# A change to a kernel

A Trainium2 kernel in raw Bass. Each change is traced through the code before it is run; then its result is given, and at the end why.

## The inputs

From the reference program:

~~~python
D_MODEL = 1024
BATCH = 1
SEQ = 512
DEPTH = 1
A_HEADS = 4
A_HEAD_DIM = 128
IDX_HEADS = 8
IDX_DIM = 64
TOPK_MAX = 256
B_HEADS = 4
B_KEY_DIM = 128
B_VAL_DIM = 128
B_CHUNK = 64
C_HEADS = 4
C_Q_RANK = 384
C_KV_RANK = 256
C_NOPE = 128
C_ROPE = 64
C_V = 128
ROPE_THETA = 10000.0
REL_BUCKETS = 32
REL_MAX_DIST = 128
D_FF = -(-8 * D_MODEL // (3 * 256)) * 256
QBLOCK = 128
EPS = 1e-6
N_BRANCH = 3
NEG_BIG = -1e30
LB_FLOOR = 1e-30
A_WIDTH = A_HEADS * A_HEAD_DIM
B_WIDTH = B_HEADS * B_VAL_DIM
C_WIDTH = C_HEADS * C_V
IN_SPLITS = (A_HEADS * A_HEAD_DIM, A_HEAD_DIM, A_HEAD_DIM,
             IDX_HEADS * IDX_DIM, IDX_DIM, IDX_HEADS,
             B_HEADS * B_KEY_DIM, B_HEADS * B_KEY_DIM,
             B_HEADS * B_VAL_DIM, B_HEADS * B_VAL_DIM,
             C_Q_RANK, C_KV_RANK, C_ROPE,
             N_BRANCH * D_MODEL)
IN_COLS = sum(IN_SPLITS)
ATTN_WIDTH = 512
N_HEADS = 8
HEAD_DIM = 64
N_KV_GROUPS = 2
HEADS_PER_GROUP = N_HEADS // N_KV_GROUPS
def setup_inputs(seed=0):
    out = dict(first_inputs(seed))
    for name, value in second_inputs(seed + 1).items():
        if name != "x":
            out[name + "_2"] = value
    return out
def setup_inputs(seed=0):
    import zlib
    import numpy as np
    out = dict(_drawn_inputs(seed))
    spreads = {}
    factors = {'mla_q_norm': 8.0,
     'mla_kv_norm': 8.0,
     'hgrn_out_norm': 8.0,
     'attn_norm': 4.16,
     'ffn_norm': 5.251,
     'final_norm': 2.828,
     'b_ada_2': 8.0,
     'norm_g_2': 8.0,
     'q_norm_g_2': 8.0,
     'k_cmp_norm_g_2': 8.0,
     'k_slc_norm_g_2': 8.0,
     'k_win_norm_g_2': 8.0,
     'cmp_pos_k_2': 8.0,
     'cmp_pos_v_2': 8.0,
     'cmp_w1_k_2': 5.345,
     'cmp_w2_k_2': 5.165,
     'ssm_a_re_2': 64.0,
     'ssm_a_im_2': 64.0,
     'ssm_log_dt_2': 64.0,
     'ssm_b_re_2': 64.0,
     'ssm_b_im_2': 64.0,
     'ssm_c_re_2': 64.0,
     'ssm_c_im_2': 64.0,
     'glu_w_2': 3.237,
     'glu_b_2': 180.244}
    for name, (base, spread) in spreads.items():
        noise = np.random.default_rng([zlib.crc32(name.encode()), seed]).standard_normal(out[name].shape)
        drawn = base * np.exp(spread * noise) if base else spread * noise
        out[name] = __import__('jax').numpy.asarray(drawn.astype(out[name].dtype))
    for name, factor in factors.items():
        out[name] = (out[name] * factor).astype(out[name].dtype)
    return out
~~~

## The kernel

This version passes the check below. Parts that the changes do not touch are left out, as marked.

~~~python
import itertools
import math
import numpy as np
import concourse.bass as bass
from concourse import mybir
F32 = mybir.dt.float32
I32 = mybir.dt.int32
BF16 = mybir.dt.bfloat16
F32R = mybir.dt.float32r
ALU = mybir.AluOpType
ACT = mybir.ActivationFunctionType
AX = mybir.AxisListType
P = 128
T = 512
NT = T // P
D = 1024
KD = D // P
# ... lines 18 to 22 left out
FF = 2816
NFF = FF // P
# ... lines 25 to 34 left out
TURN_CHUNKS = ("up_", "ff_", "dow", "wou")
# ... lines 36 to 115 left out
    at = {n: i for i, (n, _) in enumerate(plan())}
# ... lines 117 to 119 left out
    for tag, tiles in (("proj1", PROJ1), ("proj1b", PROJ1B)):
# ... lines 121 to 198 left out
    at, out = 0, {}
# ... lines 200 to 203 left out
class Tally:
    def __init__(self, known):
        self.count, self.known, self.named = {}, known, {}
    def up(self, sem, name=None, by=1):
        n = self.count[sem.name] = self.count.get(sem.name, 0) + by
        if name is not None:
            assert name not in self.named, name
            self.named[name] = n
        return n
    def at(self, name):
        return self.known[name] if self.known is not None else 1
def two_blocks_kernel(nc, wstream, ssm, xT, consts, small, pos_row, pos_col, pos_key, outT, known):
    tally = Tally(known)
    up, at = tally.up, tally.at
    base = {}
    def sb(name, cols, dt=F32):
        base[name] = -(-nc.sbuf_base // 32) * 32
        return nc.alloc_sbuf_tensor(name, [P, cols], dt)
    def rounded(name, cols):
        return nc.alloc_sbuf_tensor_at(f"{name}_r", [P, cols], F32R, offset=base[name])
# ... lines 224 to 226 left out
    tiles = sb("tiles", 22 * T)
    rows = sb("rows", 24 * P)
    wide = sb("wide", 5760)
    work = sb("work", 4608)
# ... lines 231 to 233 left out
    sml = sb("sml", sum(SMALL.values()))
    chosen = sb("chosen", NT * (NT + 1) // 2 * P, BF16)
    prow = sb("prow", T, I32)
    pcol = sb("pcol", NT, I32)
    pkey = sb("pkey", P, I32)
# ... lines 239 to 245 stand in the diff
    ROW = rows[:, 0:NT * 712].rearrange("p (n c) -> p n c", n=NT)
    coff, _ = offsets(CONST)
    soff, _ = offsets(SMALL)
    def con(name):
        a, b = coff[name]
# ... lines 251 to 256 left out
    S = [nc.alloc_psum_tensor(f"score{i}", [P, T], F32) for i in range(2)]
    U = [nc.alloc_psum_tensor(f"turn{i}", [P, T], F32) for i in range(2)]
    O = [nc.alloc_psum_tensor("sum0", [P, T], F32)]
    def part(t, a, n, **shape):
        v = t[:, a:a + n]
        return v.rearrange("p (k t) -> p k t", **shape) if shape else v
    REC_E = [part(work, 0, T), part(work, T, T)]
    REC_QK = [part(work, 2 * T, T), part(work, 3 * T, T)]
    REC_QX, REC_KX, REC_AT = part(work, 4 * T, T), part(work, 5 * T, T), part(work, 6 * T, T)
    REC_X = part(work, 7 * T, 6 * P)
# ... lines 267 to 273 left out
    CQT, CKVT = part(work, 0, 1536, k=3), part(work, 1536, 1024, k=2)
    QPET, KPET = part(work, 2560, 1024, k=2), part(work, 3584, T)
    BIAS = part(wide, 0, 5120, k=4)
    INDEX = [None] + [part(work, n * T, (n + 1) * P) for n in range(1, NT)]
    REL = [part(work, 6 * T + 8 * z, 8).bitcast(BF16) for z in range(3)]
    KEYSTEP = part(work, 6 * T + 64, P)
    def STEPS(g, cols):
        return part(work, 2 * T + g % 8 * P, P).bitcast(BF16)[:, 0:cols]
    BIAS_PARTS = [(0, (0, 1)), (0, (2, 3)), (1, (1, 2)), (1, (3,)), (2, (2, 3)), (3, (3,))]
    LOGITS = [part(work, 4 * T, T), part(work, 5 * T, T)]
    def upto(n):
# ... lines 285 to 291 stand in the diff
    GATE = [part(work, (6 + b) * T, T) for b in range(3)]
    SILU_C, MOD, GAIN2, POSB = stat[:, 192:200], stat[:, 200:224], stat[:, 224:232], stat[:, 232:240]
    R2 = part(wide, 0, NT * 1048, k=NT)
    KT2 = part(rows, 0, 4 * T, k=4)
    def HID(kv):
        return part(rows, 2048 + 128 * (kv == "v"), P, k=2)
    def HROW(kv):
        return part(work, 2 * T + 256 * (kv == "v"), 256)
    CB = part(work, 4 * T, 32 * 2 * NCMP, k=32)
    KC2, VCMP, KCT = part(rows, 2304, 256, k=2), part(rows, 2560, 128), part(rows, 2688, 64)
    CMP_P = part(probs, 0, 4 * NCMP)
    ATT = part(work, 0, 4 * T, k=NT)
    def K2(i):
        return part(work, 4 * T + i * T, T, k=NT)
    GB = [part(wide, 4712 + 32 * z, 32, k=NT) for z in range(3)]
    KCRAW = part(work, 0, P)
    GLUB = stat[:, 236:240]
    SSM_W = tiles[:, 14 * T:18 * T]
    BB = [SSM_W[:, 1024 * z:1024 * z + 512].rearrange("p (c n) -> p c n", c=4) for z in range(2)]
    CC = [SSM_W[:, 1024 * z + 512:1024 * z + 1024].rearrange("p (k t) -> p k t", k=16) for z in range(2)]
    def SSM(name, j=0):
        name = name + str(j % 2) if name in ("sr", "si", "sin", "cos", "br", "bi") else name
        i = ["t1", "t2", "wr", "wi", "sr0", "sr1", "si0", "si1", "turns", "sin0", "sin1", "cos0", "cos1",
             "br0", "br1", "bi0", "bi1"].index(name)
        return part(work, i * T, T) if i < 9 else part(rows, (i - 9) * T, T) if i < 15 else TL[:, i + 3, :]
    SC = {n: stat[:, 240 + 16 * i:256 + 16 * i] for i, n in enumerate(
# ... lines 318 to 322 left out
    gemm_full, gemm_done = sem("gemm_full"), sem("gemm_done")
    score_full, score_done = sem("score_full"), sem("score_done")
    turn_full, turn_done = sem("turn_full"), sem("turn_done")
    sum_full, sum_done = sem("sum_full"), sem("sum_done")
    steps_used = sem("steps_used")
    act_step, dve_step, pool_step = sem("act_step"), sem("dve_step"), sem("pool_step")
    ssm_in, stored = sem("ssm_in"), sem("stored")
    chunks = plan()
    chunk_at = {n: i for i, (n, _) in enumerate(chunks)}
# ... lines 332 to 337 stand in the diff
        def _(sp):
            sp.dma_start(cst[:, :], consts).then_inc(const_in, 16)
            sp.dma_start(sml[:, :], small).then_inc(small_in, 16)
            sp.dma_start(x_sb[:, :], xT).then_inc(x_in, 16)
            sp.dma_start(prow[:, :], pos_row).then_inc(small_in, 16)
            sp.dma_start(pcol[:, :], pos_col).then_inc(small_in, 16)
            sp.dma_start(pkey[:, :], pos_key).then_inc(small_in, 16)
            for i, (name, cols) in enumerate(chunks):
                if name == "proj2_0":
                    sp.wait_ge(turn_full, at("used down_7"))
# ... lines 348 to 354 stand in the diff
            sp.dma_start(outT, x_sb[:, :]).then_inc(stored, 16)
            sp.wait_ge(stored, 16)
        @block.tensor
        def _(pe):
            seen, sums = set(), [0]
            def have(name):
                if name not in seen:
                    seen.add(name)
                    i = chunk_at[name]
                    pe.wait_ge(slot_in[i % SLOTS], 16 * (i // SLOTS + 1))
                return chunk(name)
            def gemm_bank():
                n = tally.count.get("gemm_full", 0)
# ... lines 368 to 370 left out
            def score_bank():
                n = tally.count.get("score_full", 0)
# ... lines 373 to 375 left out
            def turn_bank():
                n = tally.count.get("turn_full", 0)
                if n >= 2:
                    pe.wait_ge(turn_done, n - 1)
                return U[n % 2]
            def sum_bank():
                n = sums[0]
                sums[0] += 1
                if n >= 1:
                    pe.wait_ge(sum_done, n)
                return O[0]
            def product(out, pairs):
# ... lines 388 to 398 stand in the diff
                return mm
            def feature_units(tag, tiles_, acts, to_turn=False):
                full = turn_full if to_turn else gemm_full
                for i, c in enumerate(by_threes(tiles_)):
                    w = have(f"{tag}_{i}").rearrange("p (c k n) -> p c k n", c=len(c), k=KD)
                    for e in range(len(c)):
                        b = turn_bank() if to_turn else gemm_bank()
                        mm = product(b[:, :], [(w[:, e, k, :], acts(k)) for k in range(KD)])
                        mm.then_inc(full, 1)
                        up(full)
                        if e == len(c) - 1:
                            tally.named[f"used {tag}_{i}"] = tally.count[full.name]
                        yield
            def row_units(chunk_name, cols, acts, kt=KD):
                w = have(chunk_name).rearrange("p (k n) -> p k n", k=kt)
                for n in range(NT):
                    b = gemm_bank()
                    mm = product(b[:, 0:cols], [(acts[:, k, n * P:(n + 1) * P], w[:, k, :]) for k in range(kt)])
                    mm.then_inc(gemm_full, 1)
                    up(gemm_full, f"full {chunk_name} {n}")
# ... lines 419 to 421 left out
            def feature_tiles(*a, **k):
                for _ in feature_units(*a, **k):
                    pass
# ... lines 425 to 427 left out
            def square_sums(name, src):
                pe.wait_ge(dve_step, at(f"squares {name}"))
                b = gemm_bank()
                product(b[:, :], [(ones, src[:, k, :]) for k in range(KD)]).then_inc(gemm_full, 1)
                up(gemm_full, f"full sums {name}")
            def turn(name, blocks, ready):
                b = turn_bank()
                pe.wait_ge(*ready)
                for src, r, dst in blocks:
                    mm = pe.transpose(b[0:src.shape[1], dst:dst + r], src, ident[0:r, 0:r])
                mm.then_inc(turn_full, 1)
                up(turn_full, f"full turn {name}")
            def attention(name, heads, query, key, value, width, before, turn_o=True):
                items = [(n, h) for n in range(NT) for h in range(heads)]
                last = len(items)
                for i in range(last + 3):
# ... lines 444 to 455 left out
                    if 1 <= i <= last:
# ... lines 457 to 462 left out
                        mm.then_inc(turn_full, 1)
                        up(turn_full, f"full {name} turn {i - 1}")
                    if 2 <= i <= last + 1:
# ... lines 466 to 468 left out
                        pe.wait_ge(turn_done, at(f"{name} probsT {i - 2}"))
# ... lines 470 to 480 left out
            def rows_out(name, cols, acts, w, kt, used):
                for n in range(NT):
                    b = gemm_bank()
                    product(b[:, 0:cols], [(acts(k)[:, n * P:(n + 1) * P], w(k)) for k in range(kt)]).then_inc(gemm_full, 1)
# ... lines 485 to 487 left out
            pe.wait_ge(dve_step, at("normed attn"))
            feature_tiles("proj1", PROJ1, lambda k: H[:, k, :])
            row_tiles("rows1_av", 200, H)
            pe.wait_ge(gemm_done, at("have ik"))
# ... lines 492 to 501 left out
            for h in range(4):
                q, k = TL[:, 9 + h, :], TL[:, h, :]
                pe.wait_ge(gemm_done, at("have bg"))
                pe.wait_ge(dve_step, at("keys rec"))
                def blocks(name, pairs, ready):
                    b = turn_bank()
                    pe.wait_ge(dve_step, at(ready))
                    for j, (l, r) in enumerate(pairs):
                        mm = pe.matmul(b[:, j * P:(j + 1) * P], l, r, start=True, stop=True)
                    mm.then_inc(turn_full, 1)
# ... lines 512 to 522 left out
                pe.wait_ge(turn_done, at(f"rec weights {h}"))
# ... lines 524 to 534 left out
            pe.wait_ge(turn_done, at("ckvT"))
            w = have("qb").rearrange("p (k n) -> p k n", k=3)
            for j in range(4):
                b = gemm_bank()
                product(b[:, :], [(w[:, k, j * P:(j + 1) * P], CQT[:, k, :]) for k in range(3)]).then_inc(gemm_full, 1)
# ... lines 540 to 543 left out
            for j in range(4):
                b = gemm_bank()
                product(b[:, :], [(w2[:, k, j * P:(j + 1) * P], CKVT[:, k, :]) for k in range(2)]).then_inc(gemm_full, 1)
# ... lines 547 to 552 left out
            pe.wait_ge(turn_done, at("qpeT"))
            pe.wait_ge(gemm_done, at("have vc"))
            def half(t, h):
                return t[64 * (h % 2):64 * (h % 2) + 64]
            attention("mla", 4, lambda h: [TL[:, 5 + h, :], half(QPET[:, h // 2, :], h)],
                      lambda h: [TL[:, h, :], half(KPET, h)],
                      lambda h, j: VC[:, j, h * P:(h + 1) * P], P, lambda n: None)
            pe.wait_ge(dve_step, at("increments"))
            for c_, (key, queries) in enumerate(BIAS_PARTS):
                banks = [turn_bank()]
                if len(queries) == 2:
                    n_ = tally.count["turn_full"] + 1
                    pe.wait_ge(turn_done, n_ - 1)
                    banks.append(U[n_ % 2])
                for g in range(32):
                    pe.wait_ge(dve_step, at(f"steps {c_} {g}"))
                    for e, b in enumerate(banks):
# ... lines 570 to 572 left out
                        if g == 31:
                            mm.then_inc(turn_full, 1)
                            up(turn_full)
                    if g < 31:
                        mm.then_inc(steps_used, 1)
                        up(steps_used, f"bias {c_} {g}")
# ... lines 579 to 589 stand in the diff
                if j == 0:
                    pe.wait_ge(turn_done, at("dsa oT 3"))
                for b_ in range(3):
                    b = turn_bank()
                    product(b[:, :], [(w[:, j % 2, b_, k, :], TL[:, branch[b_] + k, :]) for k in range(4)]).then_inc(turn_full, 1)
# ... lines 595 to 624 stand in the diff
                product(b[0:1, 0:384].rearrange("p (c n) -> p c n", c=3),
                        [(SILU_C[:, k:k + 1], w[:, :, k, :]) for k in range(KD)]).then_inc(gemm_full, 1)
                up(gemm_full, f"used ada_{i}")
            square_sums("final", H)
            for i in range(24):
                if i == 0:
                    b = turn_bank()
                    pe.wait_ge(gemm_done, at("have mod"))
                mm = pe.transpose(b[:, i:i + 1], MODROW[0:1, i * P:(i + 1) * P], ident[0:1, 0:1])
            mm.then_inc(turn_full, 1)
            up(turn_full)
            square_sums("block2", H)
            pe.wait_ge(dve_step, at("normed block2"))
            units = itertools.chain(feature_units("proj2", PROJ2, lambda k: H[:, k, :]), row_units("rows2_q0", 384, H),
                                    row_units("rows2_q1", 384, H), row_units("rows2_w", 280, H))
# ... lines 640 to 642 left out
            for j in range(17):
                if j < 16:
                    if j == 0:
                        pe.wait_ge(gemm_done, at("have u"))
                    r = slice(32 * (j % 4), 32 * (j % 4) + 32)
                    for z in range(2):
                        b = gemm_bank()
                        pe.matmul(b[:, :], BB[z][r, j // 4, :], TL[r, 2 + j // 4, :], start=True, stop=True)\
                            .then_inc(gemm_full, 1)
# ... lines 652 to 668 left out
            for j in range(4):
                b = gemm_bank()
                product(b[:, :], [(w[:, k, j * P:(j + 1) * P], TL[:, 2 + k, :]) for k in range(4)]).then_inc(gemm_full, 1)
                up(gemm_full)
            tally.named["used glu"] = tally.count["gemm_full"]
            pe.wait_ge(gemm_done, at("have zs"))
            for kv, tile in (("k", 0), ("v", 1)):
# ... lines 676 to 679 left out
                product(b[0:2 * NCMP, 0:256], [(CB[:, lo + l, :], w[:, l, :]) for w, lo, n in parts for l in range(n)])\
                    .then_inc(gemm_full, 1)
# ... lines 682 to 687 left out
            for kv in "kv":
                b = gemm_bank()
                pe.wait_ge(turn_done, at(f"hidden T {kv}"))
# ... lines 691 to 693 left out
                mm.then_inc(gemm_full, 1)
# ... lines 695 to 702 left out
            pe.wait_ge(turn_done, at("kT 3"))
# ... lines 704 to 713 left out
            for i in range(8):
# ... lines 715 to 720 left out
                mm.then_inc(turn_full, 1)
# ... lines 722 to 724 left out
                pe.wait_ge(turn_done, at(f"cmp probsT {i}"))
# ... lines 726 to 741 left out
            pe.wait_ge(turn_done, at("attn T 3"))
            feature_tiles("wout2", range(8), lambda k: TL[:, 6 + k, :], to_turn=True)
        @block.scalar
        def _(act):
            def step(ins, name=None, sem_=act_step):
                n = up(sem_, name)
                ins.then_inc(sem_, 1)
                act.wait_ge(sem_, n)
            drained = [0]
            def drain(fills, out, name=None, func=ACT.Identity, bias=0.0, scale=1.0, cols=T, rows_=P, src=None):
                n = drained[0]
                drained[0] += 1
                act.wait_ge(gemm_full, n + 1)
                b = G[n % 3][0:rows_, 0:cols] if src is None else src(G[n % 3])
                step(act.activation(out, b, func, bias=bias, scale=scale), name, gemm_done)
            def attention_exp(name, heads, logits=None):
                for i in range(NT * heads):
# ... lines 759 to 761 left out
                    if i >= 2:
                        act.wait_ge(turn_full, at(f"full {name} turn {i - 2}"))
                    if h == 0 and n >= 2:
                        act.wait_ge(sum_done, at(f"{name} o {n - 2}"))
                    src = S[(at(f"full {name} score {i}") - 1) % 2][:, 0:cols] if logits is None else logits(i, cols)
                    step(act.activation(probs[:, i % 2 * T:i % 2 * T + cols], src, ACT.Exp,
# ... lines 768 to 777 stand in the diff
            act.wait_ge(const_in, 16)
            act.wait_ge(small_in, 64)
            sums_out("attn")
            dest = {"iq": 0, "ik": 4, "bf": 5, "bq": 9, "aq": 13, "ak": 17, "bg": 18}
            scales = {"bq": P ** -0.5, "aq": P ** -0.5, "bg": 0.5}
            def project(tiles_, names=()):
                for n, i in tiles_:
                    drain(1, TL[:, dest[n] + i, :], f"tile {n} {i}", scale=scales.get(n, 1.0))
            project(PROJ1)
            for n in range(NT):
                drain(1, ROW[:, n, 0:200], "have ik" if n == NT - 1 else None, cols=200)
            for i in range(24):
                n = 1 + i // 8
                act.wait_ge(score_full, at(f"full index {i}"))
                if i >= 2:
                    act.wait_ge(dve_step, at(f"index added {i - 2}"))
                step(act.activation(probs[:, i % 2 * T:i % 2 * T + (n + 1) * P], S[i % 2][:, 0:(n + 1) * P], ACT.Relu),
                     f"index relu {i}", score_done)
# ... lines 796 to 798 left out
            for n in range(NT):
                k = drained[0]
                drained[0] += 1
                act.wait_ge(gemm_full, k + 1)
                step(act.activation(ROW[:, n, 584:712], G[k % 3][:, 0:128], ACT.Identity))
                step(act.activation(CKV[:, n, :], G[k % 3][:, 128:384], ACT.Identity), None, gemm_done)
            for n in range(NT):
                drain(1, CQ[:, n, :], "have bg" if n == NT - 1 else None, cols=384)
# ... lines 807 to 819 left out
            step(act.activation(w0, tiles[:, 18 * T:22 * T], ACT.Tanh), "rec gate")
            for h in range(4):
                bt = TL[:, 5 + h, :]
# ... lines 823 to 828 left out
            for j in range(4):
                drain(1, TL[:, 5 + j, :], scale=MLA_SCALE)
            for n in range(NT):
                drain(1, QPE[:, n, :], "have qpe" if n == NT - 1 else None, scale=MLA_SCALE, cols=256)
            for j in range(4):
                drain(1, TL[:, j, :])
            for n in range(NT):
                drain(1, VC[:, n, :], "have vc" if n == NT - 1 else None)
            act.wait_ge(dve_step, at("angles"))
            step(act.activation(trig[:, P:2 * P], trig[:, 0:P], ACT.Sin))
            step(act.activation(trig[:, 0:P], trig[:, 0:P], ACT.Abs))
# ... lines 840 to 858 stand in the diff
                k = drained[0]
                drained[0] += 1
                act.wait_ge(gemm_full, k + 1)
# ... lines 862 to 870 stand in the diff
            sums_out("block2")
            scale2 = {"za": 0.5, "zs": 0.25}
            dest2 = {"kcr": 0, "vcr": 1, "u": 2, "za": 6, "zs": 10}
            def drains2():
                for n, i in PROJ2:
                    drain(1, TL[:, dest2[n] + i, :], f"have {n}" if i == 3 else f"have {n} {i}", scale=scale2.get(n, 1.0))
                    yield
                for a_, c_ in ((0, 384), (384, 384), (768, 280)):
                    for n in range(NT):
                        drain(1, R2[:, n, a_:a_ + c_], "have rows2" if (a_, n) == (768, NT - 1) else None, cols=c_)
# ... lines 881 to 907 left out
            for j in range(4):
                drain(1, part(work, (4 + j) * T, T), f"glu {j}", func=ACT.Tanh, scale=0.5, bias=GLUB[:, j:j + 1])
            act.wait_ge(dve_step, at("ssm out"))
            for kv in "kv":
                drain(1, HROW(kv)[0:2 * NCMP, :], f"hidden {kv}", func=ACT.Gelu_apprx_tanh, cols=256, rows_=2 * NCMP)
            drain(1, KCRAW[0:NCMP, :], "have kc", cols=P, rows_=NCMP)
            drain(1, VCMP[0:NCMP, :], "have vcmp", cols=P, rows_=NCMP)
# ... lines 915 to 917 left out
            for i in range(8):
                n, e = divmod(i, 2)
                act.wait_ge(score_full, at(f"full cmp {i}"))
                if i >= 1:
                    act.wait_ge(turn_done, at(f"cmp probsT {i - 1}"))
                step(act.activation(CMP_P, S[(at(f"full cmp {i}") - 1) % 2][:, 0:4 * NCMP], ACT.Identity),
# ... lines 924 to 930 left out
            step(act.activation(w2t, tiles[:, 6 * T:10 * T], ACT.Tanh), "tanh za")
        @block.vector
        def _(dve):
            def step(ins, name=None, sem_=dve_step):
                n = up(sem_, name)
                ins.then_inc(sem_, 1)
                dve.wait_ge(sem_, n)
            turned = [0]
# ... lines 939 to 944 stand in the diff
                dve.wait_ge(act_step, at(f"root {name}"))
                step(dve.reciprocal(y, y))
                step(dve.tensor_tensor(z, y, y, ALU.mult))
                step(dve.tensor_tensor(z, z, a, ALU.mult))
                step(dve.tensor_scalar(z, z, -0.5, 1.5, ALU.mult, ALU.add))
                step(dve.tensor_tensor(y, y, z, ALU.mult), f"rstd {name}")
                for k in range(KD):
# ... lines 952 to 955 left out
                    if heads is not None and k >= 2:
                        split(f"{name} {k - 2}", out[:, k - 2, :], heads[:, k - 2, :], H_REST[:, k - 2, :])
                if heads is not None:
                    for k in (KD - 2, KD - 1):
                        split(f"{name} {k}", out[:, k, :], heads[:, k, :], H_REST[:, k, :])
# ... lines 961 to 968 left out
            def take_turn(name, dst, scalar=None, cols=T, rows_=P, view=None, eng=None):
                n = turned[0]
                turned[0] += 1
                dve.wait_ge(turn_full, n + 1)
                src = U[n % 2][0:rows_, 0:cols]
                if view is not None:
                    src = view(src)
# ... lines 976 to 980 left out
            def attention_max(name, heads, finish, take_o=None, logits=None):
                items = [(n, h) for n in range(NT) for h in range(heads)]
                last = len(items)
                for i in range(last + 3):
                    if i < last:
# ... lines 986 to 988 left out
                        src = S[(at(f"full {name} score {i}") - 1) % 2][:, 0:cols]
                        if i >= 2:
                            dve.wait_ge(score_done, at(f"{name} probs {i - 2}"))
                        if logits is not None:
                            src = logits(i, n, h, src)
# ... lines 994 to 1017 left out
            def probs_over_sums(name, dst, heads, gate=None):
                def finish(n):
                    last = (n + 1) * heads - 1
                    dve.wait_ge(score_done, at(f"{name} probs {last}"))
# ... lines 1022 to 1025 left out
                    dve.wait_ge(sum_full, at(f"{name} summed {last}"))
# ... lines 1027 to 1029 left out
                    if gate is None:
                        if n:
                            dve.wait_ge(turn_full, at(f"full turn {name} o {n - 1}"))
# ... lines 1033 to 1049 left out
            for i in range(24):
                n, h = 1 + i // 8, i % 8
                r, iw = probs[:, i % 2 * T:i % 2 * T + (n + 1) * P], ROW[:, n, 128 + h:129 + h]
                dve.wait_ge(score_done, at(f"index relu {i}"))
# ... lines 1054 to 1067 left out
            dve.wait_ge(gemm_done, at("have bg"))
# ... lines 1069 to 1083 left out
            for h in range(4):
# ... lines 1085 to 1097 left out
                def take_level(l):
                    m = turned[0]
                    turned[0] += 1
                    dve.wait_ge(turn_full, m + 1)
# ... lines 1102 to 1138 left out
            for n in range(NT):
                m = turned[0]
                turned[0] += 1
                dve.wait_ge(turn_full, m + 1)
# ... lines 1143 to 1175 left out
            dve.wait_ge(gemm_done, at("have qpe"))
# ... lines 1177 to 1188 left out
            inc, rest = stat[:, 64:80], stat[:, 80:96]
            tt(inc, sm("rel"), sm("rel_before"), ALU.subtract)
            for z in range(3):
                step(dve.tensor_copy(REL[z], inc), "increments" if z == 2 else None)
                step(dve.tensor_copy(rest, REL[z]))
                tt(inc, inc, rest, ALU.subtract)
            ts(KEYSTEP, pkey[:, :], con("least"), None, ALU.add)
            for c_, (key, queries) in enumerate(BIAS_PARTS):
# ... lines 1197 to 1202 left out
                for n in queries:
                    m = turned[0]
                    turned[0] += 1
                    dve.wait_ge(turn_full, m + 1)
                    lo = upto(n) + key * P
                    step(dve.tensor_tensor(BIAS[:, :, lo:lo + P], U[m % 2][:, :].rearrange("p (s h) -> p h s", h=4),
                                           chosen[:, lo:lo + P].unsqueeze(1).broadcast_to([P, 4, P]), ALU.add), None, turn_done)
            def biased(i, n, h, src):
                out = LOGITS[i % 2][:, 0:(n + 1) * P]
                tt(out, src, BIAS[:, h, upto(n):upto(n + 1)], ALU.add)
# ... lines 1213 to 1218 stand in the diff
                    dve.wait_ge(gemm_done, at(f"gate {j} {b_}"))
                    m = turned[0]
                    turned[0] += 1
                    dve.wait_ge(turn_full, m + 1)
                    stt(m1 if b_ else m0, GATE[b_], 1.0, U[m % 2][:, :], ALU.add, ALU.mult, None, turn_done)
                    if b_ == 1:
# ... lines 1225 to 1245 stand in the diff
                dve.wait_ge(gemm_done, at(f"ff gate {j}"))
                stt(a, a, 1.0, hb, ALU.add, ALU.mult)
                m = turned[0]
                turned[0] += 1
                dve.wait_ge(turn_full, m + 1)
# ... lines 1251 to 1259 stand in the diff
            m = turned[0]
            turned[0] += 1
            dve.wait_ge(turn_full, m + 1)
            step(dve.tensor_tensor(MOD, U[m % 2][:, 0:24], sm("b_ada"), ALU.add), None, turn_done)
            stt(GAIN2, MOD[:, 8:16], 1.0, sm("g_2"), ALU.add, ALU.mult)
            rms_scale("block2", lambda k: GAIN2[:, k:k + 1], H, shift=lambda k: MOD[:, k:k + 1])
# ... lines 1266 to 1318 left out
            for j in range(16):
# ... lines 1320 to 1324 left out
                t1, t2, wr, wi, br, bi_, sr, si = [SSM(n, j) for n in ("t1", "t2", "wr", "wi", "br", "bi", "sr", "si")]
# ... lines 1326 to 1353 left out
            dve.wait_ge(gemm_done, at("have zs"))
            step(dve.memset(CB, 0.0))
            for i, kv in enumerate("kv"):
                if i:
                    dve.wait_ge(gemm_done, at("hidden k"))
                pos = sm(f"pos_{kv}")
                for g in range(2):
                    r = slice(64 * g, 64 * g + 64)
                    src = TL[r, i, :].rearrange("p (n l) -> p l n", l=16)
# ... lines 1363 to 1368 left out
            dve.wait_ge(gemm_done, at("have vcmp"))
# ... lines 1370 to 1381 left out
            dve.wait_ge(gemm_done, at("have rows2"))
# ... lines 1383 to 1451 left out
            for n in range(NT):
                m = turned[0]
                turned[0] += 1
                dve.wait_ge(turn_full, m + 1)
# ... lines 1456 to 1462 left out
            def step(ins, name=None):
                n = up(pool_step, name)
                ins.then_inc(pool_step, 1)
                pool.wait_ge(pool_step, n)
# ... lines 1467 to 1503 left out
~~~

## The check

Each version is built for the chip and then run in the instruction-level simulator with its race detector on. The run must end, and the outputs must be finite and agree with the reference within bounds. A version can fail by a data race, a semaphore race, a deadlock, NaN or inf, wrong values, a read of memory that it has not written, or a refusal by the build. The simulator fills memory that was never written with NaN and refuses most reads of bytes that still belong to an earlier tile.

## Change 1, to the kernel above

~~~diff
--- before.py
+++ after.py
@@ -239,7 +239,7 @@
     stat = sb("stat", 512)
     trig = sb("trig", 2 * NT * 32)
     ring_r, h_r, wide_r = rounded("ring", SLOTS * CHUNK), rounded("h_sb", KD * T), rounded("wide", 5760)
-    rows_r, work_r = rounded("rows", 24 * P), rounded("work", 4608)
+    rows_r, work_r, tiles_r = rounded("rows", 24 * P), rounded("work", 4608), rounded("tiles", 22 * T)
     X = x_sb[:, :].rearrange("p (k t) -> p k t", k=KD)
     H = h_sb[:, :].rearrange("p (k t) -> p k t", k=KD)
     TL = tiles[:, :].rearrange("p (k t) -> p k t", k=22)
@@ -285,7 +285,19 @@
         return n * (n + 1) // 2 * P
     H_HEAD = part(wide_r, 0, KD * T, k=KD)
     H_REST = h_r[:, :].rearrange("p (k t) -> p k t", k=KD)
-    FF_HEAD = [part(rows_r, 0, 2 * KD * P), part(work_r, 4 * T, 2 * KD * P)]
+    HEADS = [[part(rows_r, z * KD * P, KD * P) for z in range(3)],
+             [part(wide_r, 8 * T, KD * P), part(work_r, 4 * T, KD * P), part(work_r, 2 * T, KD * P)]]
+    HIDDEN_HEAD = [part(work_r, (6 + z) * T, T) for z in range(3)] + [part(wide_r, 10 * T, T)]
+    HIDDEN_HEAD += [H_HEAD[:, k, :] for k in range(KD)] + [H_REST[:, k, :] for k in range(KD)]
+    HIDDEN_HEAD += [part(work_r, z * T, T) for z in range(2)]
+    TL_REST = tiles_r[:, :].rearrange("p (k t) -> p k t", k=22)
+    SPLIT = [f"gate_{j}" for j in range(8)] + [f"wout_{i}" for i in range(3)] + [f"ff_{j}" for j in range(NFF)] + \
+            [f"down_{j}" for j in range(8)]
+    def head_of(name, q, n=1):
+        return HEADS[(SPLIT.index(name) + 1) % 2][q // KD][:, q % KD * P:(q % KD + n) * P]
+    def parts_of(name):
+        cols = chunks[chunk_at[name]][1]
+        return [(z, c, min(KD * P, cols - c)) for z, c in enumerate(range(0, cols, KD * P))]
     SIDE = [2, 1, 1] * 5 + [2]
     MODROW = rows
     MIX = [0, 1, 2, 3, 4, 18, 19, 20]
@@ -332,6 +344,8 @@
     def chunk(name, t=ring):
         i = chunk_at[name]
         return t[:, (i % SLOTS) * CHUNK:(i % SLOTS) * CHUNK + chunks[i][1]]
+    def used(name):
+        return turn_full if name[:3] in TURN_CHUNKS else gemm_full, at(f"used {name}")
     block = nc.Block()
     with block:
         @block.sync
@@ -348,7 +362,7 @@
                     sp.dma_start(SSM_W, ssm).then_inc(ssm_in, 16)
                 if i >= SLOTS:
                     last = chunks[i - SLOTS][0]
-                    sp.wait_ge(turn_full if last[:3] in TURN_CHUNKS else gemm_full, at(f"used {last}"))
+                    sp.wait_ge(*used(last))
                 sp.dma_start(ring[:, (i % SLOTS) * CHUNK:(i % SLOTS) * CHUNK + cols],
                              wstream[i, :, 0:cols]).then_inc(slot_in[i % SLOTS], 16)
             sp.wait_ge(dve_step, at("out ready"))
@@ -388,11 +402,15 @@
                 for i, (l, r) in enumerate(pairs):
                     mm = pe.matmul(out, l, r, start=(i == 0), stop=(i == len(pairs) - 1))
                 return mm
-            def split_product(out, weights, acts, ready=()):
-                last = len(weights) - 1
-                for k, ((wh, wr), (ah, ar)) in enumerate(zip(weights, acts)):
+            def split_product(out, name, q0, acts, ready=None):
+                last = len(acts) - 1
+                for k, (ah, ar) in enumerate(acts):
+                    q = q0 + k
+                    if q % KD == 0:
+                        pe.wait_ge(dve_step, at(f"split {name} {q // KD}"))
                     if ready:
                         pe.wait_ge(dve_step, at(ready[k]))
+                    wh, wr = head_of(name, q), chunk(name, ring_r)[:, q * P:(q + 1) * P]
                     pe.matmul(out, wh, ah, start=(k == 0), stop=False)
                     pe.matmul(out, wh, ar, start=False, stop=False)
                     mm = pe.matmul(out, wr, ah, start=False, stop=(k == last))
@@ -579,11 +597,12 @@
             attention("dsa", 4, lambda h: [TL[:, 13 + h, :]], lambda h: [TL[:, 17, :]],
                       lambda h, j: ROW[:, j, 0:128], P, lambda n: None)
             branch = {0: 13, 1: 9, 2: 5}
+            acts = [(H_HEAD[:, k, :], H_REST[:, k, :]) for k in range(KD)]
             for j in range(8):
-                w = have(f"gate_{j}").rearrange("p (b k n) -> p b k n", b=3, k=KD)
                 for b_ in range(3):
                     b = gemm_bank()
-                    product(b[:, :], [(w[:, b_, k, :], H[:, k, :]) for k in range(KD)]).then_inc(gemm_full, 1)
+                    split_product(b[:, :], f"gate_{j}", b_ * KD, acts,
+                                  None if j or b_ else [f"split attn {k}" for k in range(KD)]).then_inc(gemm_full, 1)
                     up(gemm_full)
                 tally.named[f"used gate_{j}"] = tally.count["gemm_full"]
                 w = have(f"up_{j // 2}").rearrange("p (e b k n) -> p e b k n", e=2, b=3, k=4)
@@ -595,30 +614,32 @@
                     up(turn_full)
                 if j % 2:
                     tally.named[f"used up_{j // 2}"] = tally.count["turn_full"]
-            pe.wait_ge(dve_step, at("mixed"))
-            feature_tiles("wout", range(8), lambda k: TL[:, MIX[k], :], to_turn=True)
+            mixed = [(H_HEAD[:, k, :], TL_REST[:, MIX[k], :]) for k in range(KD)]
+            for j in range(8):
+                b = turn_bank()
+                split_product(b[:, :], f"wout_{j // 3}", j % 3 * KD, mixed,
+                              None if j else [f"split mixed {k}" for k in range(KD)]).then_inc(turn_full, 1)
+                up(turn_full)
+                if j % 3 == 2 or j == 7:
+                    tally.named[f"used wout_{j // 3}"] = tally.count["turn_full"]
             square_sums("ffn", H)
-            acts = [(H_HEAD[:, k, :], H_REST[:, k, :]) for k in range(KD)]
             for j in range(NFF):
-                pe.wait_ge(dve_step, at(f"split ff_{j}"))
-                head = FF_HEAD[j % 2].rearrange("p (b k n) -> p b k n", b=2, k=KD)
-                rest = chunk(f"ff_{j}", ring_r).rearrange("p (b k n) -> p b k n", b=2, k=KD)
                 b = gemm_bank()
-                split_product(b[:, :], [(head[:, 0, k, :], rest[:, 0, k, :]) for k in range(KD)], acts,
-                              () if j else [f"split ffn {k}" for k in range(KD)]).then_inc(gemm_full, 1)
+                split_product(b[:, :], f"ff_{j}", 0, acts,
+                              None if j else [f"split ffn {k}" for k in range(KD)]).then_inc(gemm_full, 1)
                 up(gemm_full)
                 b = turn_bank()
-                split_product(b[:, :], [(head[:, 1, k, :], rest[:, 1, k, :]) for k in range(KD)], acts).then_inc(turn_full, 1)
+                split_product(b[:, :], f"ff_{j}", KD, acts).then_inc(turn_full, 1)
                 up(turn_full)
                 tally.named[f"used ff_{j}"] = tally.count["turn_full"]
-            pe.wait_ge(dve_step, at("silu c"))
-            pe.wait_ge(turn_done, at("ff hidden"))
+            hidden = [(HIDDEN_HEAD[k], TL_REST[:, k, :]) for k in range(NFF)]
             for j in range(8):
-                w = have(f"down_{j}").rearrange("p (k n) -> p k n", k=NFF)
                 b = turn_bank()
-                product(b[:, :], [(w[:, k, :], TL[:, k, :]) for k in range(NFF)]).then_inc(turn_full, 1)
+                split_product(b[:, :], f"down_{j}", 0, hidden,
+                              None if j else [f"split hidden {k}" for k in range(NFF)]).then_inc(turn_full, 1)
                 up(turn_full)
                 tally.named[f"used down_{j}"] = tally.count["turn_full"]
+            pe.wait_ge(dve_step, at("silu c"))
             for i in range(8):
                 b = gemm_bank()
                 w = have(f"ada_{i}").rearrange("p (c k n) -> p c k n", c=3, k=KD)
@@ -768,10 +789,16 @@
                                         bias=stat[:, 8 + i % 2:9 + i % 2], scale=1.0,
                                         accum_out=stat[:, 16 + (n % 2) * 8 + h:17 + (n % 2) * 8 + h]),
                          f"{name} probs {i}", score_done)
-            def weights_head(name, dst):
-                i = chunk_at[name]
+            def weights_head(name):
+                i, n = chunk_at[name], SPLIT.index(name)
                 act.wait_ge(slot_in[i % SLOTS], 16 * (i // SLOTS + 1))
-                step(act.activation(dst, chunk(name), ACT.Identity), f"head {name}")
+                if n >= 2:
+                    act.wait_ge(*used(SPLIT[n - 2]))
+                for z, c, cols in parts_of(name):
+                    step(act.activation(head_of(name, z * KD, cols // P), chunk(name)[:, c:c + cols], ACT.Identity),
+                         f"head {name} {z}")
+            def head(name, dst, src):
+                step(act.activation(dst, src, ACT.Identity), f"head {name}")
             def sums_out(name):
                 drain(1, work[:, 0:T], f"mean {name}", bias=con("misc")[:, 1:2], scale=1.0 / D)
                 step(act.activation(work[:, T:2 * T], work[:, 0:T], ACT.Sqrt), f"root {name}")
@@ -840,19 +867,29 @@
             step(act.activation(trig[:, 0:P], trig[:, 0:P], ACT.Sin, bias=con("misc")[:, 2:3], scale=-1.0), "trig")
             attention_exp("mla", 4)
             attention_exp("dsa", 4, lambda i, cols: LOGITS[i % 2][:, 0:cols])
+            act.wait_ge(dve_step, at("dsa done"))
+            for k in range(KD):
+                head(f"attn {k}", H_HEAD[:, k, :], H[:, k, :])
+                if k == 1:
+                    weights_head("gate_0")
+            weights_head("gate_1")
             for j in range(8):
                 for b_ in range(3):
-                    if j >= 1 or b_ == 0:
-                        act.wait_ge(dve_step, at(f"mixed {j - 1}") if j else at("dsa done"))
+                    if j >= 1:
+                        act.wait_ge(dve_step, at(f"mixed {j - 1}"))
                     drain(1, GATE[b_], f"gate {j} {b_}", func=ACT.Tanh, scale=0.5)
+                if j < 7:
+                    weights_head(SPLIT[j + 2])
+            for k in range(KD):
+                act.wait_ge(dve_step, at(f"mixed {k}"))
+                head(f"mixed {k}", H_HEAD[:, k, :], TL[:, MIX[k], :])
+            for name in ("wout_1", "wout_2", "ff_0", "ff_1"):
+                weights_head(name)
             step(act.activation(SILU_C, sm("c2"), ACT.Tanh, scale=0.5), "tanh c")
-            act.wait_ge(dve_step, at("mixed"))
-            for j in range(2):
-                weights_head(f"ff_{j}", FF_HEAD[j])
             sums_out("ffn")
             for k in range(KD):
                 act.wait_ge(dve_step, at(f"normed ffn {k}"))
-                step(act.activation(H_HEAD[:, k, :], H[:, k, :], ACT.Identity), f"head ffn {k}")
+                head(f"ffn {k}", H_HEAD[:, k, :], H[:, k, :])
             for j in range(NFF):
                 if j >= 2:
                     act.wait_ge(turn_done, at(f"ff {j - 2}"))
@@ -862,9 +899,16 @@
                 step(act.activation(part(work, j % 2 * T, T), G[k % 3][:, :], ACT.Tanh, scale=0.5))
                 step(act.activation(part(work, (2 + j % 2) * T, T), G[k % 3][:, :], ACT.Identity, scale=0.5),
                      f"ff gate {j}", gemm_done)
-                if j + 2 < NFF:
-                    act.wait_ge(turn_full, at(f"used ff_{j}"))
-                    weights_head(f"ff_{j + 2}", FF_HEAD[j % 2])
+                if j + 1 < NFF:
+                    weights_head(SPLIT[SPLIT.index(f"ff_{j}") + 2])
+                if 2 <= j < 6:
+                    head(f"hidden {j - 2}", HIDDEN_HEAD[j - 2], TL[:, j - 2, :])
+            act.wait_ge(*used(f"ff_{NFF - 1}"))
+            for k in range(4, NFF):
+                act.wait_ge(turn_done, at(f"ff {k}"))
+                head(f"hidden {k}", HIDDEN_HEAD[k], TL[:, k, :])
+            for j in range(1, 8):
+                weights_head(f"down_{j}")
             for i in range(8):
                 drain(1, MODROW[0:1, 384 * i:384 * i + 384], "have mod" if i == 7 else None, cols=384, rows_=1)
             sums_out("final")
@@ -939,6 +983,11 @@
             def split(name, x, head, rest):
                 dve.wait_ge(act_step, at(f"head {name}"))
                 tt(rest, x, head.bitcast(F32), ALU.subtract, f"split {name}")
+            def weights_split(name, only=(0, 1, 2)):
+                for z, c, cols in parts_of(name):
+                    if z in only:
+                        split(f"{name} {z}", chunk(name)[:, c:c + cols], head_of(name, z * KD, cols // P),
+                              chunk(name, ring_r)[:, c:c + cols])
             def rms_scale(name, gain, out, source=X, shift=None, heads=None):
                 a, y, z = work[:, 0:T], work[:, T:2 * T], work[:, 2 * T:3 * T]
                 dve.wait_ge(gemm_done, at(f"mean {name}"))
@@ -1213,6 +1262,12 @@
                 return out
             attention_max("dsa", 4, probs_over_sums("dsa", lambda n: work[:, 0:T], 4), o_to_tiles("dsa", 13), biased)
             step(dve.memset(stat[:, 60:61], 0.0), "dsa done")
+            for k in range(KD):
+                split(f"attn {k}", H[:, k, :], H_HEAD[:, k, :], H_REST[:, k, :])
+                if k == 1:
+                    weights_split("gate_0", (0,))
+            weights_split("gate_0", (1, 2))
+            weights_split("gate_1")
             for j in range(8):
                 m0, m1 = part(work, 0, T), part(work, T, T)
                 for b_ in range(3):
@@ -1225,21 +1280,25 @@
                         tt(m0, m0, m1, ALU.add)
                     if b_ == 2:
                         tt(TL[:, MIX[j], :], m0, m1, ALU.add, f"mixed {j}")
-            step(dve.memset(stat[:, 60:61], 0.0), "mixed")
-            def add_to_x(scalar):
+                if j < 7:
+                    weights_split(SPLIT[j + 2])
+            for k in range(KD):
+                split(f"mixed {k}", TL[:, MIX[k], :], H_HEAD[:, k, :], TL_REST[:, MIX[k], :])
+            weights_split("wout_1")
+            def add_to_x(scalar, after=None):
                 for j in range(8):
                     m = turned[0]
                     turned[0] += 1
                     dve.wait_ge(turn_full, m + 1)
                     stt(X[:, j, :], U[m % 2][:, :], scalar(j), X[:, j, :], ALU.mult, ALU.add, None, turn_done)
+                    if after and j in after:
+                        weights_split(after[j])
             dve.wait_ge(act_step, at("tanh c"))
             stt(SILU_C, SILU_C, 1.0, sm("c2"), ALU.add, ALU.mult)
             ts(GLUB, sm("glu_b"), 0.5, None, ALU.mult)
             ts(SILU_C, SILU_C, 0.5, None, ALU.mult, name="silu c")
-            add_to_x(lambda j: 0.5)
+            add_to_x(lambda j: 0.5, {2: "wout_2", 5: "ff_0", 7: "ff_1"})
             squares("ffn")
-            for j in range(2):
-                split(f"ff_{j}", chunk(f"ff_{j}"), FF_HEAD[j], chunk(f"ff_{j}", ring_r))
             rms_scale("ffn", lambda k: sm("g_ffn")[:, k:k + 1], H, heads=H_HEAD)
             for j in range(NFF):
                 a, hb = part(work, j % 2 * T, T), part(work, (2 + j % 2) * T, T)
@@ -1251,9 +1310,14 @@
                 step(dve.tensor_tensor(TL[:, j, :], a, U[m % 2][:, :], ALU.mult), f"ff {j}", turn_done)
                 if j == NFF - 1:
                     tally.named["ff hidden"] = tally.named[f"ff {j}"]
-                if j + 2 < NFF:
-                    split(f"ff_{j + 2}", chunk(f"ff_{j + 2}"), FF_HEAD[j % 2], chunk(f"ff_{j + 2}", ring_r))
-            add_to_x(lambda j: 1.0)
+                if j + 1 < NFF:
+                    weights_split(SPLIT[SPLIT.index(f"ff_{j}") + 2])
+                if 3 <= j < 7:
+                    split(f"hidden {j - 3}", TL[:, j - 3, :], HIDDEN_HEAD[j - 3], TL_REST[:, j - 3, :])
+            for k in range(4, NFF):
+                split(f"hidden {k}", TL[:, k, :], HIDDEN_HEAD[k], TL_REST[:, k, :])
+            weights_split("down_1")
+            add_to_x(lambda j: 1.0, {j: f"down_{j + 2}" for j in range(6)})
             squares("final")
             rms_scale("final", lambda k: sm("g_final")[:, k:k + 1], X)
             squares("block2")
~~~

### Trace

1. The diff in order.
- `tiles_r`: an F32R alias over `tiles`, no new bytes.
- `HEADS`, `HIDDEN_HEAD`, `TL_REST`, `SPLIT`, `head_of`, `parts_of`: head buffers in `rows`, `wide`, `work`, `h_sb`, plus a 41-name chunk order.
- `used(name)`: semaphore and count at which a chunk is free. The sync queue now calls it.
- PE `split_product`: takes a chunk name and waits on `split {name} z`.
- PE gates, wout, ff and down all use `split_product`. The waits on `mixed` and `ff hidden` go, and the wait on `silu c` moves after the downs.
- ACT `weights_head`: waits on the slot and on `used(SPLIT[n - 2])`. New heads cover attn, mixed and hidden.
- ACT main stream: four weight heads now stand before `tanh c`.
- DVE `weights_split`: new splits, and `add_to_x` gains an `after` map.

2. Indices. `SPLIT` gives gate_0..7 = 0..7, wout_0..2 = 8..10, ff_0..21 = 11..32, down_0..7 = 33..40. `(index + 1) % 2` puts gate_0, wout_0, wout_2, ff_1 and down_1 in `HEADS[1]`, and gate_1, wout_1, ff_0 and down_0 in `HEADS[0]`. Neighbours alternate, so `n - 2` is the previous tenant of the same buffer. The wait names the right one.

3. Do the regions overlap? `HEADS[0]` is rows 0..3072, exactly 24 * 128. `HEADS[1]` is wide 4096..5120, work 2048..3072 and work 1024..2048. `H_HEAD` is wide 0..4096. `HIDDEN_HEAD[0..2]` is work 3072..4608 and `[3]` is wide 5120..5632, below 5760. ff chunks have 2048 columns, so z = 0, 1 only, and `hb` at work 1024..2048 does not meet them. wout_2 has two tiles, also z = 0, 1. The 22 entries of `HIDDEN_HEAD` are 4 + 8 + 8 + 2. All distinct.

4. Gate start. Is `rows` still read when head gate_1 overwrites it? ACT waits on `dsa done`, a DVE step after `attention_max`, whose `finish` waits on `sum_full` for the last item. The last readers of `ROW[:, j, 0:128]` are therefore complete. BIAS in wide is read by DVE itself before that step. Closed.

5. attn split. ACT writes `H_HEAD[k]`, DVE waits on `head attn k` and writes `H_REST[k]` over H[k]. PE waits on `split attn k` at j = 0, b_ = 0. The gate_0 part z = 0 comes after k = 1 on both ACT and DVE, so for that part the two orders agree. PE only needs both before its first product. Fine.

6. Gate loop, j = 0. ACT drains three gates, then runs `weights_head("gate_2")`, waiting on used gate_0, whose last `gemm_full` the third drain has just seen. DVE finishes `mixed 0`, then splits gate_2. At j = 6 the pair is wout_0, waiting on used gate_6. At j = 7 there is none. The plan order and SLOTS are in lines left out; nothing printed contradicts the slot waits.

7. mixed. ACT waits on `mixed k`, then overwrites `H_HEAD[k]`. It has already drained gate 7 b 2, so PE has finished reading H_HEAD. DVE writes `TL_REST[MIX[k]]` over its own source after the head. Closed.

8. Now the wout phase, the engines side by side.
- ACT: `head mixed 0..7`, then `for name in ("wout_1", "wout_2", "ff_0", "ff_1"): weights_head(name)`, then `step(act.activation(SILU_C, ...), "tanh c")`.
- DVE: `split mixed 0..7`, `weights_split("wout_1")`, then `dve.wait_ge(act_step, at("tanh c"))`, three small ops, then `add_to_x`.
- PE: for j in 0..7, `turn_bank()`, product, `turn_full` + 1.

9. Question: can ACT reach `tanh c` before DVE drains any wout bank? wout_1 has n = 9, so it waits on used gate_7, which is done. wout_2 has n = 10, so `act.wait_ge(*used(SPLIT[8]))` waits on used wout_0. `TURN_CHUNKS` holds "wou", so this is `turn_full`. The name is set on PE at `j % 3 == 2`. With N turns before this phase, its count is N + 3, meaning products j = 0, 1 and 2 are complete.

10. Can PE finish j = 2 unaided? `turn_bank` reads n = `turn_full` count. For j = 0, n = N and it waits `turn_done >= N - 1`. For j = 1 it waits N. Both are met by the up products that DVE drained before `mixed 7`. For j = 2, n = N + 2 and it waits `turn_done >= N + 1`. Increment N + 1 of `turn_done` is the DVE drain of wout j = 0.

11. Who makes that increment? Only `add_to_x` at its j = 0, `stt(X..., None, turn_done)`. On DVE it stands behind the wait on `at("tanh c")`. That count is ACT's own, and every earlier ACT step on `act_step`, wout_2's head parts among them, must come first. Each engine takes its stream in order, so nothing overtakes.

12. The cycle: ACT (head wout_2) needs `turn_full >= N + 3`; PE (wout j = 2) needs `turn_done >= N + 1`; DVE (first add_to_x) needs `tanh c`; `tanh c` is behind ACT's head wout_2. Could an earlier increment satisfy a member? `turn_done` comes only from drained turns, and exactly N exist before. `turn_full` stands at N + 2. No slack on any of the three.

13. Does an unseen ACT step carry the name `tanh c`? `up` asserts that names are unique, and the step in the diff carries it. The printed order is decisive. In the old code ACT reached `tanh c` straight after the gate drains, so DVE was free.

14. The remaining places, briefly. In the ff loop, `weights_head` for ff_{j+2} waits on used ff_j, whose bank DVE drains without any later head. Hidden heads 0..3 are covered by the wait on `ff {j - 2}`. Hidden 4..21 overwrite H_HEAD and H_REST only after used ff_21. ACT reaches `down_2` waiting on used down_0, while DVE drains down j = 0 before splitting down_2, so there is no cycle. MODROW in rows is written after the ada product, behind all downs on PE.

15. Operand legality: ACT and DVE write SBUF F32R aliases, and PE pairs F32R with F32R. The Trainium skill page on TensorE states that matmuls start and complete in program order, so the `used` counts mean what they say. Nothing earlier than wout shows a race or an unwritten read.

16. Weighing: the only fault found is the three-engine cycle at wout, and it holds on every schedule. The forecast is a hang with ACT at head wout_2, PE at wout tile 2 and DVE at the wait for `tanh c`.

Verdict before the run: it deadlocks (chance of passing: 3 in 100).

### Result

The version deadlocked.

~~~text
DeadlockException: Deadlock detected!
simulate(): machine quiescent with 11 timeline(s) still parked — deadlock:
  Core 0: ACT waits for PE, PE waits for DVE, DVE waits for ACT.
  Core 0: ACT is stuck at I-7744 (Activation, kernel.py:798): turn_full (Sem111) is 128 and must be >= 129. PE I-3494 (Matmult, kernel.py:416) would add 1, but comes 24 instructions after I-3470, where PE is stuck; 135 more instructions would add to it.
  Core 0: PE is stuck at I-3470 (EventSemaphore, just before kernel.py:414): turn_done (Sem112) is 126 and must be >= 127. DVE I-11044 (TensorScalarPtr, kernel.py:1063) would add 1, but comes 4 instructions after I-11037, where DVE is stuck; 137 more instructions would add to it.
  Core 0: DVE is stuck at I-11037 (TensorScalarPtr, kernel.py:1063): act_step (Sem116) is 99 and must be >= 106. ACT I-7744 (Activation, kernel.py:798) would add 1, but ACT is stuck at it; 193 more instructions would add to it.
  Core 0: PL is stuck at I-13533 (TensorTensor, kernel.py:1537): dve_step (Sem117
~~~

## Trying a fix

Step 12 found this cycle. Its N is 126: ACT in wout_2's head needs `turn_full` 129, PE needs `turn_done` 127, DVE needs `act_step` 106, seven steps past 99. `tanh c` must precede every head that waits on an undrained wout bank.

~~~diff
--- before.py
+++ after.py
@@ -884,7 +884,7 @@
                 act.wait_ge(dve_step, at(f"mixed {k}"))
                 head(f"mixed {k}", H_HEAD[:, k, :], TL[:, MIX[k], :])
+            step(act.activation(SILU_C, sm("c2"), ACT.Tanh, scale=0.5), "tanh c")
             for name in ("wout_1", "wout_2", "ff_0", "ff_1"):
                 weights_head(name)
-            step(act.activation(SILU_C, sm("c2"), ACT.Tanh, scale=0.5), "tanh c")
             sums_out("ffn")
             for k in range(KD):
~~~

ACT now issues `tanh c` without any wait on wout. DVE can drain wout tile 0, PE can fill tile 2, and head wout_2 is released; ff_0 and ff_1 follow the drains at j = 5 and 7. No step or byte is added. The ff and down phases, never reached before, could hide a race or a slot wait on the left-out plan, but their printed orders agree, so a pass is likely. Chance of passing: 77 in 100.

The patched version passed the check.

The pass confirms that wout, ff and down run to the end within bounds in the simulator; the patched version was not run on a chip. The patch cures the cycle: every wait and copy stays, and it gives up no part of the change. The forecast has ff_0 and ff_1 "follow the drains at j = 5 and 7". That holds for DVE's splits; ACT's heads wait through `used` on `turn_full`, raised by PE's products 5 and 7. The printed code shows no other place to mend.

## Why change 1 failed

The rule comes from the code and the message: a wait must not stand ahead, on its own queue, of a step that its fulfilment needs. Before the change, ACT's heads of ff_0 and ff_1 stood behind `tanh c`, and no wait on a wout product stood ahead of `tanh c` on ACT, so no such wait could hold DVE's first drain back. A chip would hang too (not run): the debugging page of the Trainium skill lists an unsatisfiable set of semaphore waits as a cause.

The trace in hindsight. Step 12 decided it, resting on 9 to 11. The 24 instructions between PE's stop and the awaited increment are tile 2's 8 × 3 matmuls. One detail of step 14 is false: "Hidden 4..21 overwrite H_HEAD and H_REST". `HIDDEN_HEAD` gives 4 to 11 to `H_HEAD` and 12 to 19 to `H_REST`; 20 and 21 go to work 0..1024, where the wait on `ff {k}` also orders them behind DVE's reads. Step 6 rests on the left-out plan order and SLOTS. The failing run stops at wout and leaves the ff and down claims open; the patched version's pass supports them in the simulator. No second fault showed.

To carry over. When buffer-reuse waits are added to one engine's stream, follow each to the engine that fulfils it and check that this chain needs nothing standing later in the waiting engine's own stream, such as a small named step behind a prefetch loop.
